# A change to a kernel

A Trainium2 kernel in Tile. Each change is traced through the code before it is run; then its result is given, and at the end why.

## The inputs

From the reference program:

~~~python
D_MODEL = 1024
BATCH = 1
SEQ = 256
DEPTH = 1
HEAD_DIM = 64
N_HEADS_MOBA = 8
N_HEADS_SB = 8
MOBA_WIDTH = N_HEADS_MOBA * HEAD_DIM
SB_WIDTH = N_HEADS_SB * HEAD_DIM
N_BRANCHES = 2
IN_WIDTH = 3 * MOBA_WIDTH + 3 * SB_WIDTH + N_BRANCHES * D_MODEL
MOBA_BLOCK = 256
MOBA_TOPK = 3
MOBA_Q_CHUNK = 16
SB_Q_BLOCK = 128
D_FF = 2816
CONV_WIDTH = 3
REL_BUCKETS = 32
REL_MAX_DIST = 128
NORM_EPS = 1e-6
NEG_INF = -1e30
DEPTH_2 = 2
CHUNK = 64
ROPE_THETA = 10000.0
EPS = 1e-6
Q_BLOCK = 128
DSA_Q_BLOCK = 32
A_HEADS = D_MODEL // (4 * HEAD_DIM)
A_VDIM = 2 * HEAD_DIM
B_HEADS = D_MODEL // (2 * HEAD_DIM)
IDX_HEADS = 8
IDX_DIM = 32
TOPK_MAX = 256
C_HEADS = D_MODEL // HEAD_DIM
C_LEFT_CHUNKS = 8
MAX_REL = 256
REL_TABLE = MAX_REL + CHUNK
MIX_WIDTH = A_HEADS * A_VDIM + B_HEADS * HEAD_DIM
EVEN_PROJ = sum(EVEN_SIZES)
EVEN_SPLITS = [sum(EVEN_SIZES[:i + 1]) for i in range(len(EVEN_SIZES) - 1)]
_drawn_inputs = setup_inputs
def setup_inputs(seed=0):
    out = dict(first_inputs(seed))
    for name, value in second_inputs(seed + 1).items():
        if name != "x":
            out[name + "_2"] = value
    return out
def setup_inputs(seed=0):
    import zlib
    import numpy as np
    out = dict(_drawn_inputs(seed))
    spreads = {}
    factors = {'even_subln_2': 52.358, 'odd_rel_bias_2': 6.353, 'b_conv': 2.82, 'norm_g_2': 3.088}
    for name, (base, spread) in spreads.items():
        noise = np.random.default_rng([zlib.crc32(name.encode()), seed]).standard_normal(out[name].shape)
        drawn = base * np.exp(spread * noise) if base else spread * noise
        out[name] = __import__('jax').numpy.asarray(drawn.astype(out[name].dtype))
    for name, factor in factors.items():
        out[name] = (out[name] * factor).astype(out[name].dtype)
    return out
~~~

## The kernel

This version passes the check below. Parts that the changes do not touch are left out, as marked.

~~~python
import math
from contextlib import ExitStack
import numpy as np
import concourse.bass as bass
import concourse.tile as tile
from concourse import mybir
F32 = mybir.dt.float32
F32R = mybir.dt.float32r
AF = mybir.ActivationFunctionType
ALU = mybir.AluOpType
AX = mybir.AxisListType
S = 256
# ... lines 13 to 31 left out
def u_cols(name, srcs, k=8):
    subs = []
    w = sum(x[2] for x in srcs)
    for i in range(0, k, 2):
        dmas, off = [], 0
        for src, c0, cw in srcs:
            s = src[i * 128:(i + 2) * 128, c0:c0 + cw].rearrange("(a p) n -> p a n", p=128)
            dmas.append((off, cw, w, s))
            off += cw
        subs.append(Sub(dmas, 2 * w, [(i + a, 0, a * w, w) for a in range(2)]))
    return Unit(name, subs)
# ... lines 43 to 48 left out
class Builder:
    def __init__(self, ctx, tc, a, out):
# ... lines 51 to 53 left out
        pp = ctx.enter_context(tc.tile_pool(name="ps", bufs=1, space=bass.MemoryType.PSUM))
# ... lines 55 to 60 left out
        self.F = T([128, NF * 1024], F32, "F")
# ... lines 62 to 68 left out
        self.mod = T([128, 48], F32, "mod")
# ... lines 70 to 72 left out
        self.PS = pp.tile([128, 8, 512], F32, name="PS")
# ... lines 74 to 82 left out
    def f(self, i, n=1):
        return self.F[:, i * 1024:(i + n) * 1024]
    def h(self, i):
        return self.F[:, i * 512:(i + 1) * 512]
    def bank(self, b):
        return self.PS[:, b, :]
# ... lines 89 to 97 left out
    def trbank(self):
        self.trb ^= 1
        return 6 + self.trb
    def split(self, H, L, src, engine="act"):
        nc = self.nc
        if engine == "act":
            nc.scalar.activation(H, src, AF.Copy)
# ... lines 105 to 112 left out
    def issue(self):
        if self.dmapos >= len(self.stream):
            return
        kind, e = self.stream[self.dmapos]
        r = self.raw[self.dmapos % NRAW]
        self.dmapos += 1
        if kind == "ada":
            self.nc.sync.dma_start(r, self.a["w_adaT"][e * 128:(e + 1) * 128, :])
            return
        for off, cw, w, src in e.dmas:
            k = e.n // w
            dst = r[:, :e.n].rearrange("p (a n) -> p a n", a=k)[:, :, off:off + cw]
            self.nc.sync.dma_start(dst, src)
    def prep_one(self):
        kind, e = self.stream[self.pos]
        r = self.raw[self.pos % NRAW]
        self.pos += 1
        if kind == "ada":
            self.nc.vector.tensor_tensor_reduce(r, r, self.cb, 1.0, self.vec[:, V_BADA + e:V_BADA + e + 1],
                                                ALU.mult, ALU.add, self.mod[:, e:e + 1])
# ... lines 133 to 137 left out
    def pump(self, limit=None):
        while self.pos < len(self.stream):
            if self.stream[self.pos][0] == "sub" and self.hl - self.released >= NB:
                break
            if limit is not None:
# ... lines 143 to 146 left out
    def use(self, t, sub, lhs, out, first, last):
# ... lines 148 to 153 left out
        for kt in kts:
            xH, xL = lhs(kt)
            ps = [q for q in sub.parts if q[0] == kt]
            for _, n, off, w in ps:
# ... lines 158 to 162 left out
            for _, n, off, w in ps:
# ... lines 164 to 183 left out
    def tick(self):
# ... lines 185 to 187 left out
        while self.side and self.credit >= 1:
            self.credit -= 1
            self.side.pop(0)()
# ... lines 191 to 194 left out
    def drain(self):
        self.flush_due()
        while self.side:
            self.side.pop(0)()
            self.flush_due()
    def zip_steps(self, units, run):
        n = len(units)
        for i in range(n + 2):
            if i >= 2:
                run(1, units[i - 2])
            if i < n:
                run(0, units[i])
    def rstd(self, ss, out, eps, scale=None):
        nc = self.nc
        tot = self.s1()
        nc.vector.scalar_tensor_tensor(tot, ss[:, 0:1], eps, ss[:, 1:2], op0=ALU.add, op1=ALU.add)
        nc.gpsimd.tensor_tensor(out, tot, self.mhalf[:, 0:1], op=ALU.pow)
    def sumsq_x(self, t):
        nc = self.nc
        ss = self.s1(2)
        for i in range(2):
            nc.scalar.activation(self.junk, self.x[:, t, i * 512:(i + 1) * 512], AF.Square,
                                 scale=1.0 / 32, accum_out=ss[:, i:i + 1])
# ... lines 218 to 220 left out
    def pre_T(self, t, src, g):
        nc = self.nc
        banks = []
        for b in range(2):
            ps = self.bank(self.trbank())
# ... lines 226 to 229 left out
            for c in range(4):
                kt = b * 4 + c
                nc.scalar.activation(self.XT[:, 0, t, kt, :], ps[:, c * 128:(c + 1) * 128], AF.Identity,
                                     scale=g[:, kt:kt + 1])
            for c in range(4):
                kt = b * 4 + c
                nc.vector.scalar_tensor_tensor(self.XT[:, 1, t, kt, :], ps[:, c * 128:(c + 1) * 128],
                                               g[:, kt:kt + 1], self.XT[:, 0, t, kt, :].bitcast(F32),
                                               op0=ALU.mult, op1=ALU.subtract)
# ... lines 239 to 242 left out
    def postnorm2(self, t, banks, half, gslot, yslot):
# ... lines 244 to 247 left out
        def sq(n):
            nc.scalar.activation(self.junk, self.bank(banks[n]), AF.Square, scale=sc, accum_out=ss[:, n:n + 1])
        def mul(n):
            c = slice(n * 512, (n + 1) * 512)
            nc.vector.tensor_tensor(yg[:, c], self.bank(banks[n]), self.f(gslot)[:, c], op=ALU.mult)
# ... lines 253 to 257 left out
        for n in range(2):
            c = slice(n * 512, (n + 1) * 512)
            nc.vector.scalar_tensor_tensor(self.x[:, t, c], yg[:, c], r, self.x[:, t, c], op0=ALU.mult, op1=ALU.add)
    def boundary2(self, t, banks, half, gpre, delay, yslot):
        self.postnorm2(t, banks, half, 0, yslot)
        if gpre is None:
# ... lines 264 to 267 left out
        self.next_pre(t, gpre, delay)
    def next_pre(self, t, gpre, delay):
# ... lines 270 to 272 left out
        self.later(delay, lambda: self.pre_T(t, self.x[:, t, :], g))
        self.prenorm2(t, g)
    def gain(self, src_row):
        self.nc.gpsimd.dma_start(self.f(0), src_row.to_broadcast([128, 1024]))
    def tr_hidden(self, hid, nchunk, slot):
        nc = self.nc
        ps = self.bank(self.trbank())
# ... lines 280 to 290 left out
    def ffn_units(self, name, wg, c0, wu, c1, wd):
        us = []
        for j in range(5):
            us.append(("G", j, u_cols(f"{name}G{j}", [(wg, c0 + j * 512, 512)])))
            us.append(("U", j, u_cols(f"{name}U{j}", [(wu, c1 + j * 512, 512)])))
            if j:
                us.append(("D", j - 1, u_rows(f"{name}D{j - 1}", wd, (j - 1) * 512, 4, (j - 1) * 4)))
        us.append(("T", 5, u_cols(f"{name}T", [(wg, c0 + 2560, 256), (wu, c1 + 2560, 256)])))
        us.append(("D", 4, u_rows(f"{name}D4", wd, 2048, 4, 16)))
        us.append(("D", 5, u_rows(f"{name}D5", wd, 2560, 2, 20)))
        return us
    def ffn2(self, us, grow, half, gpre):
# ... lines 303 to 305 left out
        def run(t, e):
# ... lines 307 to 319 left out
            if kind == "G":
                nc.scalar.activation(sg, ps, AF.Silu, scale=r)
            elif kind == "U":
                nc.vector.scalar_tensor_tensor(hid, ps, r, sg, op0=ALU.mult, op1=ALU.mult)
                self.later(2, lambda: self.tr_hidden(hid, 4, slot))
            else:
                nc.scalar.activation(sg[:, :256], ps[:, :256], AF.Silu, scale=r)
                nc.vector.scalar_tensor_tensor(hid[:, :256], ps[:, 256:], r, sg[:, :256], op0=ALU.mult,
                                               op1=ALU.mult)
                self.later(2, lambda: self.tr_hidden(hid, 2, slot))
        self.zip_steps(us, run)
    def conv(self, t, src, ch, n, ub, out, after=None):
        nc = self.nc
        ps = self.bank(self.trbank())
# ... lines 334 to 340 left out
        nc.scalar.activation(u[:, :, 2:], ps[:, :n * 128].rearrange("p (c s) -> p c s", c=n), AF.Copy)
# ... lines 342 to 344 left out
        for c in range(n):
            o = out[:, c * 128:(c + 1) * 128]
            nc.scalar.activation(o, u[:, c, 2:130], AF.Identity, scale=wc(2, c),
                                 bias=self.vec[:, V_BC + ch + c:V_BC + ch + c + 1])
        for k in (1, 0):
            for c in range(n):
                o = out[:, c * 128:(c + 1) * 128]
                nc.vector.scalar_tensor_tensor(o, u[:, c, k:k + 128], wc(k, c), o, op0=ALU.mult, op1=ALU.add)
    def ffn1(self, us):
        nc = self.nc
        nc.gpsimd.dma_start(self.f(0), self.a["g_final"].to_broadcast([128, 1024]))
        def finish(t, j, n, cv, cg):
            nc.scalar.activation(cg, cg, AF.Gelu_apprx_tanh)
            nc.vector.tensor_tensor(cg, cg, cv, op=ALU.mult)
# ... lines 359 to 361 left out
        def run(t, e):
# ... lines 363 to 372 left out
            ev = self.h(4 + (1 if kind == "U" else 0))
            cv, cg = self.h(6 + t), self.h(8 + t)
            nc.scalar.activation(ev, ps, AF.Copy)
            if kind == "G":
                self.later(1, lambda: self.conv(t, ev, j * 4, 4, self.f(6), cv))
            elif kind == "U":
                def go():
                    self.conv(t, ev, 22 + j * 4, 4, self.f(7), cg)
                    finish(t, j, 4, cv, cg)
                self.later(1, go)
            else:
                def go2():
                    self.conv(t, ev[:, :256], 20, 2, self.f(6), cv[:, :256])
                    self.conv(t, ev[:, 256:], 42, 2, self.f(7), cg[:, :256])
                    finish(t, j, 2, cv[:, :256], cg[:, :256])
                self.later(1, go2)
        self.zip_steps(us, run)
    def boundary_final(self, t, bk):
        nc = self.nc
        tmp = self.f(2 + t)
        for n in range(2):
            nc.vector.tensor_tensor(tmp[:, n * 512:(n + 1) * 512], self.bank(bk[n]),
                                    self.f(1)[:, n * 512:(n + 1) * 512], op=ALU.mult)
        nc.vector.tensor_tensor(self.x[:, t, :], self.x[:, t, :], tmp, op=ALU.add)
# ... lines 397 to 399 left out
        nc.vector.scalar_tensor_tensor(self.x[:, t, :], self.x[:, t, :], r, self.f(0), op0=ALU.mult,
                                       op1=ALU.mult)
        self.next_pre(t, 0, 4)
    def tr_split(self, src, ncol, H, L):
        nc = self.nc
        ps = self.bank(self.trbank())
# ... lines 406 to 411 left out
    def k_views(self, slots):
        return [self.R[s].rearrange("p (c s) -> p c s", c=4) for s in slots]
    def attn_pu(self, t, q, k, v, hs, ocol, bias, mode, lamn=None, dst=None, fslot=1):
# ... lines 415 to 419 left out
        def ps_of(i):
            return self.PS[:, 2 + i % 2, (i // 2) * W:(i // 2 + 1) * W]
# ... lines 422 to 428 left out
        def soft():
            mx = self.s1(4)
            sm = st[0] = self.s1(4)
            for i in (0, 2, 1, 3):
                nc.vector.tensor_tensor_reduce(sf[:, i, :], ps_of(i), bias(i), 1.0, -3.0e38, ALU.add, ALU.max,
                                               mx[:, i:i + 1])
            nc.vector.tensor_scalar(mx, mx, -1.0, None, op0=ALU.mult)
            for i in (0, 2, 1, 3):
                nc.scalar.activation(sf[:, i, :], sf[:, i, :], AF.Exp, bias=mx[:, i:i + 1],
                                     accum_out=sm[:, i:i + 1])
        def comb():
            r = self.s1(4)
            nc.vector.reciprocal(r, st[0])
            for i in (0, 1):
                rl = self.s1()
                nc.vector.tensor_scalar(rl, r[:, 2 * i + 1:2 * i + 2], lamn, None, op0=ALU.mult)
                nc.vector.tensor_scalar(sf[:, 2 * i + 1, :], sf[:, 2 * i + 1, :], rl, None, op0=ALU.mult)
                nc.vector.scalar_tensor_tensor(sf[:, 2 * i, :], sf[:, 2 * i, :], r[:, 2 * i:2 * i + 1],
                                               sf[:, 2 * i + 1, :], op0=ALU.mult, op1=ALU.add)
        def scale():
            r = self.s1(4)
            nc.vector.reciprocal(r, st[0])
            for i in range(4):
                nc.vector.tensor_scalar(sf[:, i, :], sf[:, i, :], r[:, i:i + 1], None, op0=ALU.mult)
# ... lines 453 to 455 left out
        def tr():
            for kt in range(t + 1):
                ps = self.bank(self.trbank())
                for m, i in enumerate(rows):
                    nc.tensor.transpose(ps[:, m * 128:(m + 1) * 128], sf[:, i, kt * 128:(kt + 1) * 128], self.ident)
                R = self.R[10 + (kt if t else self.trb)]
                pt[kt] = R
                self.split(R[:, :nh * 128], R[:, 512:512 + nh * 128], ps[:, :nh * 128])
        def pv_diff():
            o = self.bank(4 + t)
            for m in range(nh):
                oc = ocol + m * 128
                for kt in range(t + 1):
                    R = pt[kt]
                    x = (R[:, m * 128:(m + 1) * 128], R[:, 512 + m * 128:512 + (m + 1) * 128])
                    self.mm3(o[:, oc:oc + 128], x, [y[:, oc:oc + 128] for y in v(kt)], kt == 0, kt == t)
        def pv():
            self.ob ^= 1
            o = self.bank(4 + self.ob)
            for m in range(2):
                oc = ocol + m * 128
                for kt in range(t + 1):
                    R = pt[kt]
                    x = [R[:, i * 512 + m * 256:i * 512 + (m + 1) * 256] for i in range(2)]
                    w = [y[:, oc:oc + 128] for y in v(kt)]
                    self.mm3(o[:, m * 256:(m + 1) * 256], w, x, kt == 0, kt == t)
            o4 = o.rearrange("p (m h s) -> p m h s", m=2, h=2)
            d = dst.rearrange("p (c s) -> p c s", s=128)[:, hs // 2:hs // 2 + 2, :]
            nc.scalar.activation(d[0:64], o4[0:64, :, 0, :], AF.Copy)
            nc.vector.tensor_copy(d[64:128], o4[64:128, :, 1, :])
        if mode == "diff":
            return [qk, lambda: (soft(), comb()), tr, pv_diff]
        return [qk, lambda: (soft(), scale()), tr, pv]
    def pipeline(self, pus):
        out = []
        n = len(pus)
        for i in range(n + 2):
            if i < n:
                out.append(pus[i][0])
            if 0 <= i - 1 < n:
                out.append(pus[i - 1][2])
            if i < n:
                out.append(pus[i][1])
            if 0 <= i - 1 < n:
                out.append(pus[i - 1][3])
        return out
    def o_split(self, t, o, kt0):
        self.split(self.XT[:, 0, t, kt0:kt0 + 4, :], self.XT[:, 1, t, kt0:kt0 + 4, :],
                   o.rearrange("p (c s) -> p c s", c=4))
    def o_T(self, t, o, kt0):
        self.tr_split(o, 4, self.XT[:, 0, t, kt0:kt0 + 4, :], self.XT[:, 1, t, kt0:kt0 + 4, :])
    def split_v(self, ps, r, slot, w=512):
        nc = self.nc
        R = self.R[slot]
        H, L = R[:, :w], R[:, 512:512 + w]
        if r is None:
            self.split(H, L, ps)
        else:
            nc.scalar.activation(H, ps, AF.Identity, scale=r)
            nc.vector.scalar_tensor_tensor(L, ps, r, H.bitcast(F32), op0=ALU.mult, op1=ALU.subtract)
    def v_of(self, slots):
        return lambda kt: (self.R[slots[kt]][:, :512], self.R[slots[kt]][:, 512:])
    def block1(self):
# ... lines 519 to 547 stand in the diff
            for t in range(2):
                bias = lambda i, t=t, g=g: self.f(6 + g).rearrange("p (i w) -> p i w", i=4)[
                    :, i, (0 if t else 128):256]
                pus.append(self.attn_pu(t, qa[t], ka, self.v_of(va), g * 4, g * 256, bias, "soft", dst=oa[t],
                                        fslot=1 + len(pus) % 2))
        tasks = self.pipeline(pus)
# ... lines 554 to 569 stand in the diff
                    self.drain()
                self.split_v(self.bank(b), None, vb[t])
                if t == 1:
                    self.later(1, lambda: self.side.extend(self.sb_tasks(qb, kb, vb)))
            else:
# ... lines 575 to 581 stand in the diff
            for s in (3, 6):
                nc.scalar.activation(self.f(s + t), self.f(s + t), AF.Sigmoid)
        ybk = {0: ((0, 1), (2, 3)), 1: ((4, 5), (0, 1))}
        def runy(t, e):
            kind, u = e
            bk = ybk[t][kind == "ys"]
            slot = (10 if kind == "ya" else 2) + t
            self.mm(t, u, self.lhsR(slot), lambda n: self.bank(bk[n]), 0, 3)
            g = self.f((3 if kind == "ya" else 6) + t)
            for n in range(2):
                gn = g[:, n * 512:(n + 1) * 512]
                nc.vector.tensor_tensor(gn, self.bank(bk[n]), gn, op=ALU.mult)
            if kind == "ys":
                nc.vector.tensor_tensor(g, g, self.f(3 + t), op=ALU.add)
                self.later(3, lambda: (
                    self.tr_split(g[:, :512], 4, self.XT[:, 0, t, 0:4, :], self.XT[:, 1, t, 0:4, :]),
                    self.tr_split(g[:, 512:], 4, self.XT[:, 0, t, 4:8, :], self.XT[:, 1, t, 4:8, :])))
        self.zip_steps([("ya", us["ya"]), ("ys", us["ys"])], runy)
        self.col_to_row(16, self.f(1))
        def runo(t, e):
            kind, u = e
            bk = (2, 3) if t == 0 else (4, 5)
            self.mm(t, u, lhs[t], lambda n: self.bank(bk[n]), 0, 7)
            if kind == "o1":
                self.boundary_mix1(t, bk)
        self.zip_steps([("o0", us["o0"]), ("o1", us["o1"])], runo)
        self.later(6, lambda: self.col_to_row(40, self.f(1)))
        self.ffn1(self.b1f)
    def keep(self, n):
        r = self.kept[:, self.kp:self.kp + n]
        self.kp += n
        return r
    def col_to_row(self, c0, dst):
        nc = self.nc
        for b in range(2):
            ps = self.bank(self.trbank())
            for c in range(4):
                nc.tensor.transpose(ps[:, c * 128:(c + 1) * 128],
                                    self.mod[:, c0 + b * 4 + c:c0 + b * 4 + c + 1].to_broadcast([128, 128]),
                                    self.ident)
            nc.scalar.activation(dst[:, b * 512:(b + 1) * 512], ps, AF.Copy)
    def boundary_mix1(self, t, bk):
        nc = self.nc
        tmp = self.f(3 + t)
        for n in range(2):
            nc.vector.tensor_tensor(tmp[:, n * 512:(n + 1) * 512], self.bank(bk[n]),
                                    self.f(1)[:, n * 512:(n + 1) * 512], op=ALU.mult)
        nc.vector.tensor_tensor(self.x[:, t, :], self.x[:, t, :], tmp, op=ALU.add)
        ss = self.sumsq_x(t)
        r = self.s1()
        self.rstd(ss, r, EPS)
        nc.scalar.activation(tmp, self.x[:, t, :], AF.Identity, scale=r)
        if t == 0:
            nc.vector.scalar_tensor_tensor(self.sc[:, 8:16], self.mod[:, 32:40], 1.0,
                                           self.vec[:, V_GFFN:V_GFFN + 8], op0=ALU.add, op1=ALU.mult)
        def go():
            for b in range(2):
                ps = self.bank(self.trbank())
                for c in range(4):
                    kt = b * 4 + c
                    nc.tensor.transpose(ps[:, c * 128:(c + 1) * 128], tmp[:, kt * 128:(kt + 1) * 128], self.ident)
                m = self.h(12 + t * 2 + b)
                for c in range(4):
                    kt = b * 4 + c
                    nc.vector.tensor_scalar(m[:, c * 128:(c + 1) * 128], ps[:, c * 128:(c + 1) * 128],
                                            self.sc[:, 8 + kt:9 + kt], self.mod[:, 24 + kt:25 + kt], op0=ALU.mult,
                                            op1=ALU.add)
# ... lines 649 to 658 stand in the diff
        if rope is not None:
            rope(ev)
        if kind == "q":
            H, L = self.q_views(slots[t])
        else:
            H, L = [y[:, :, t * 128:(t + 1) * 128] for y in self.k_views(slots)]
        self.later(delay, lambda: self.tr_split(ev, 4, H, L))
    def sb_tasks(self, q, k, v):
        nc = self.nc
        kv = self.k_views(k)
        qv = self.k_views(q)
        z = self.PS[:, 2:4, 0:384]
        A = self.f(1)[:, :768].rearrange("p (h w) -> p h w", h=2)
        sp = self.f(2)[:, :768].rearrange("p (h w) -> p h w", h=2)
        R3 = lambda i: self.R[i][:, :768].rearrange("p (h w) -> p h w", h=2)
        sH, sL, aH, aL = R3(2), R3(3), R3(4), R3(5)
        vv = self.v_of(v)
        def diag(x):
            for c in (0, 256):
                nc.gpsimd.affine_select(out=x[:, :, c:c + 128], in_=x[:, :, c:c + 128], pattern=[[0, 2], [1, 128]],
                                        compare_op=ALU.is_gt, fill=0.0, base=0, channel_multiplier=-1)
        def pu(p):
            def qk():
                for j in range(2):
                    p0 = j * 64
                    o = self.bank(2 + j)
                    for kt, c, w in ((0, 0, 256), (1, 256, 128)):
                        kk = [y[p0:p0 + 64, p, kt * 128:(kt + 1) * 128] for y in kv]
                        self.mm3(o[:, c:c + w], kk, [y[p0:p0 + 64, p, kt * 128:256] for y in qv], kt == 0, False)
            def s1():
                nc.scalar.activation(A, z, AF.Abs)
                nc.scalar.activation(A, A, AF.Exp, scale=-1.0)
                nc.scalar.activation(A, A, AF.Ln, bias=1.0)
                nc.vector.scalar_tensor_tensor(sp, z, 0.0, A, op0=ALU.max, op1=ALU.add)
                diag(sp)
                self.split(sH, sL, sp)
            def acc():
                for j in range(2):
                    o = self.bank(2 + j)
                    for y in (sH, sL):
                        nc.tensor.matmul(o[:, 0:384], lhsT=self.tri, rhs=y[:, j, :], start=False, stop=False,
                                         skip_group_check=True)
                    for y in (sH, sL):
                        nc.tensor.matmul(o[:, 128:256], lhsT=self.ones, rhs=y[:, j, 256:384], start=False,
                                         stop=y is sL, skip_group_check=True)
            def s2():
                nc.scalar.activation(A, z, AF.Exp)
                diag(A)
                self.split(aH, aL, A)
            def pv():
                self.ob ^= 1
                o = self.bank(4 + self.ob)
                o3 = o.rearrange("p (h s) -> p h s", h=2)
                c = p * 128
                w0, w1 = [[y[:, c:c + 128] for y in vv(kt)] for kt in range(2)]
                x0 = [y[:, :, 0:256] for y in (aH, aL)]
                x1 = [y[:, :, 256:384] for y in (aH, aL)]
                self.mm3(o3, w0, x0, True, False)
                self.mm3(o3[:, :, 128:256], w1, x1, False, True)
                d = self.f(5).rearrange("p (t c s) -> p t c s", t=2, c=4)[:, :, p, :]
                o4 = o.rearrange("p (h t s) -> p h t s", h=2, t=2)
                nc.scalar.activation(d[0:64], o4[0:64, 0], AF.Copy)
# ... lines 721 to 738 left out
    def odd(self, us, grow, gpre):
# ... lines 740 to 753 left out
        def pus(half, t):
            out = []
            for g in range(2):
                bias = lambda i, g=g: self.f(6 + g).rearrange("p (i w) -> p i w", i=4)[:, i, (0 if t else 128):256]
                out.append(self.attn_pu(t, q[half][t], k[half], self.v_of(v[half]), g * 4, g * 256, bias, "soft",
                                        dst=o[half][t], fslot=1 + g))
            return out
        def run(t, e):
# ... lines 762 to 764 left out
            if kind == "q":
                if t not in r8:
                    r8[t] = self.keep(1)
                    nc.vector.tensor_scalar(r8[t], rs[t], 0.125, None, op0=ALU.mult)
                self.evac_qk(t, b, "q", q[half], 6 + t, r8[t])
            elif kind == "k":
                self.evac_qk(t, b, "k", k[half], 8 + t, rs[t])
            else:
                if half and t == 0:
                    self.drain()
                self.split_v(self.bank(b), rs[t], v[half][t])
# ... lines 776 to 785 left out
        for half in range(2):
            for kind in "qkv":
                seq.append((kind, half, us[kind + str(half)]))
        self.mixer_tail(seq, run, us, gpre, (4, 1))
    def mixer_tail(self, seq, run, us, gpre, yslots):
        self.zip_steps(seq, run)
        def wo(t):
            bk = (0, 1) if t == 0 else (2, 3)
            for n in ("o0", "o1"):
                self.mm(t, us[n], self.lhsX(t), lambda n: self.bank(bk[n]), 0, 7)
            self.boundary2(t, bk, False, gpre, 6 if t == 0 else 4, yslots[t])
        self.flush_due()
        while len(self.side) > self.left:
            self.side.pop(0)()
# ... lines 800 to 802 left out
    def even(self, us, grow, gpre):
# ... lines 804 to 815 left out
        def rope(t, ev, nh, dim, scr):
            hd = dim // 2
            c0, s0 = (C_COS, C_SIN) if dim == 64 else (C_COS3, C_SIN3)
            co = self.cst[:, c0 + t * dim:c0 + (t + 1) * dim][:, None, :].to_broadcast([128, nh, dim])
            si = self.cst[:, s0 + t * dim:s0 + (t + 1) * dim].rearrange("p (two d) -> p two d", two=2)
            si = si[:, None, :, :].to_broadcast([128, nh, 2, hd])
            e3 = ev.rearrange("p (h d) -> p h d", h=nh)
            e4 = ev.rearrange("p (h two d) -> p h two d", h=nh, two=2)
            s = scr[:, :nh * dim]
            nc.vector.tensor_tensor(s.rearrange("p (h two d) -> p h two d", h=nh, two=2), e4[:, :, ::-1, :], si,
                                    op=ALU.mult)
            nc.vector.tensor_tensor(e3, e3, co, op=ALU.mult)
            nc.vector.tensor_tensor(ev, ev, s, op=ALU.add)
        def idx_evac(t, b):
            xi = self.h(6 + t)[:, :512]
            nc.scalar.activation(xi[:, :296], self.bank(b)[:, :296], AF.Identity, scale=rs[t])
            nc.vector.tensor_scalar(wi[:, t * 8:t * 8 + 8], xi[:, 288:296], 1.0 / 16, None, op0=ALU.mult)
            rope(t, xi[:, :288], 9, 32, self.h(8 + t))
            nc.vector.tensor_copy(xi[:, 288:384].rearrange("p (c d) -> p c d", c=3),
                                  xi[:, 256:288][:, None, :].to_broadcast([128, 3, 32]))
# ... lines 836 to 838 left out
        def score_tasks(t):
# ... lines 840 to 853 left out
            def wsum():
                s = acc[t]
                cmv = self.cm[:, 256 - W:256]
                for hh in range(8):
                    g, c = hh % 4, hh // 4
                    nc.vector.scalar_tensor_tensor(s, rel[:, g, c], wi[:, t * 8 + hh:t * 8 + hh + 1],
                                                   cmv if hh == 0 else s, op0=ALU.mult, op1=ALU.add)
            def top(n):
                for _ in range(n):
# ... lines 863 to 865 left out
            def mask():
                nc.vector.tensor_scalar(acc[t], acc[t], -2.0e38, NEG, op0=ALU.is_gt, op1=ALU.mult)
            return [qk, relu, wsum] + [lambda: top(2)] * 4 + [mask]
        def soft_pus(t):
            out = []
            for g in range(2):
                out.append(self.attn_pu(t, bq[t], bk_, self.v_of(bv), g * 4, g * 256, lambda i: acc[t], "soft",
                                        dst=ob[t], fslot=1 + g))
# ... lines 874 to 881 left out
        def diff_norm(t):
# ... lines 883 to 887 left out
            nc.vector.tensor_scalar(ss, ss, 1.0 / 128, EPS, op0=ALU.mult, op1=ALU.add)
            nc.gpsimd.tensor_tensor(r, ss, self.mhalf, op=ALU.pow)
            for m in range(4):
                nc.vector.scalar_tensor_tensor(oa[t][:, m * 128:(m + 1) * 128], ps[:, m * 128:(m + 1) * 128],
                                               r[:, m:m + 1], self.subln, op0=ALU.mult, op1=ALU.mult)
        def run(t, e):
# ... lines 894 to 897 left out
            rp = lambda ev: rope(t, ev, 8, 64, scr)
            if kind == "i":
                r8[t] = self.keep(1)
                nc.vector.tensor_scalar(r8[t], rs[t], 0.125, None, op0=ALU.mult)
# ... lines 902 to 904 left out
            elif kind in ("bq", "aq"):
                self.evac_qk(t, b, "q", bq if kind == "bq" else aq, 6 + t, r8[t], rp, 3)
            elif kind in ("bk", "ak"):
                self.evac_qk(t, b, "k", bk_ if kind == "bk" else ak, 8 + t, rs[t], rp, 3)
            elif kind == "bv":
                self.split_v(self.bank(b), rs[t], bv[t])
# ... lines 911 to 913 left out
            else:
                if t == 0:
                    self.drain()
                self.split_v(self.bank(b), rs[t], av[t])
                ts = self.pipeline(diff_pus(t)) + [lambda: diff_norm(t)]
                ts += [lambda: self.o_split(t, ob[t], 4), lambda: self.o_T(t, oa[t], 0)]
                self.side.extend(ts)
                self.left = len(ts)
        seq = [(n, us[n]) for n in ("i", "bq", "bk", "bv", "aq", "ak", "av")]
        self.mixer_tail(seq, run, us, gpre, (3, 4))
    def tables(self):
        nc, a = self.nc, self.a
        oh = self.F[0:32, 5 * 1024:5 * 1024 + 384]
        rel = self.F[0:32, 5 * 1024 + 384:5 * 1024 + 392]
        exch = self.F[:, 5 * 1024 + 776:5 * 1024 + 904]
        nc.gpsimd.dma_start(exch, a["exch"])
        nc.gpsimd.dma_start(oh, a["onehot"])
        nc.gpsimd.dma_start(rel, a["rel_biasT"])
        ps = self.PS[0:8, 6, 0:384]
        nc.tensor.matmul(ps, lhsT=rel, rhs=oh, start=True, stop=True)
        rrow = self.F[0:8, 5 * 1024 + 392:5 * 1024 + 776]
        nc.vector.tensor_copy(rrow, ps)
        nc.vector.memset(rrow[:, 256:384], NEG)
        scr = self.dram.tile([8, 384], F32, name="relrows")
        nc.gpsimd.dma_start(scr, rrow)
        for g in range(2):
            fg = self.f(6 + g)
            nc.gpsimd.dma_start(fg.rearrange("p (i w) -> p i w", i=4),
                                bass.AP(tensor=scr.tensor, offset=scr.offset + g * 4 * 384,
                                        ap=[[1, 128], [384, 4], [1, 256]]))
            for i in range(2):
                b = self.bank(self.trbank())
                nc.tensor.matmul(b, lhsT=exch, rhs=fg[:, i * 512:(i + 1) * 512], start=True, stop=True)
                nc.scalar.activation(fg[:, i * 512:(i + 1) * 512], b, AF.Copy)
        nc.vector.tensor_copy(self.tri, self.cst[:, C_TRI:C_TRI + 128])
    def lam(self):
        nc = self.nc
        lam_in, sub_in = self.h(10)[:, 0:256], self.h(10)[:, 256:384]
        nc.gpsimd.dma_start(lam_in, self.a["even_lambda"].to_broadcast([128, 256]))
        nc.gpsimd.dma_start(sub_in, self.a["even_subln"].to_broadcast([128, 128]))
        l2 = self.keep(2)
        for i in range(2):
            nc.vector.tensor_tensor_reduce(lam_in[:, i * 128:i * 128 + 64], lam_in[:, i * 128:i * 128 + 64],
                                           lam_in[:, i * 128 + 64:i * 128 + 128], 1.0, 0.0, ALU.mult, ALU.add,
                                           l2[:, i:i + 1])
        nc.scalar.activation(l2, l2, AF.Exp)
        self.lamn = self.keep(1)
        nc.vector.scalar_tensor_tensor(self.lamn, l2[:, 1:2], -(0.8 - 0.6 * math.exp(-0.3 * 0)), l2[:, 0:1],
                                       op0=ALU.add, op1=ALU.subtract)
        nc.vector.tensor_scalar(self.subln, sub_in, 1.0 - (0.8 - 0.6 * math.exp(0.0)), None, op0=ALU.mult)
    def build(self):
        nc, a = self.nc, self.a
        tc = self.tc
        T = self.ctx.enter_context(tc.tile_pool(name="sb2", bufs=1))
        self.mhalf = T.tile([128, 4], F32, name="mhalf")
        self.kept = T.tile([128, 96], F32, name="kept")
        self.kp = 0
        self.rsb = T.tile([128, 4], F32, name="rsb")
        self.rsi = 0
        self.rs = {}
        self.tail = T.tile([128, 44, 2], F32, name="tail")
        self.subln = T.tile([128, 128], F32, name="subln")
        self.cb = self.f(0)
        w_in = a["w_in"]
# ... lines 978 to 989 stand in the diff
        b1["o1"] = u_rows("o1", a["w_out"], 512, 4, 4)
        self.b1u = b1
        self.b1f = self.ffn_units("f", a["w_up"], 0, a["w_up"], FF, a["w_down"])
        st = self.stream
        def add(u, ada=()):
            for i, s in enumerate(u.subs):
                st.append(("sub", s))
                if i < len(ada):
                    st.append(("ada", ada[i]))
        for kt in range(8):
            st.append(("ada", kt))
# ... lines 1001 to 1008 stand in the diff
        for l in range(2):
            for i in range(2):
                ff[l, i] = self.ffn_units(f"l{l}{i}", a["ffn_wg"][l, i], 0, a["ffn_wu"][l, i], 0, a["ffn_wd"][l, i])
        ew, ow = a["even_w_in"], a["odd_w_in"]
        ev = {"i": u_cols("i", [(ew, 3072, 296)])}
        for i, n in enumerate(("aq", "ak", "av", "bq", "bk", "bv")):
            ev[n] = u_cols(n, [(ew, i * 512, 512)])
        od = {}
        for i, n in enumerate(("q0", "q1", "k0", "k1", "v0", "v1")):
            od[n] = u_cols(n, [(ow, i * 512, 512)])
        for d, w in ((ev, a["even_w_out"]), (od, a["odd_w_out"])):
            d["o0"] = u_rows("o0", w, 0, 4, 0)
            d["o1"] = u_rows("o1", w, 512, 4, 4)
        for l, (d, order) in enumerate(((ev, ("i", "bq", "bk", "bv", "aq", "ak", "av", "o0", "o1")),
                                        (od, ("q0", "k0", "v0", "q1", "k1", "v1", "o0", "o1")))):
            for _, _, u in ff[l, 0]:
                add(u)
            for n in order:
# ... lines 1027 to 1035 stand in the diff
        for _ in range(NRAW):
            self.issue()
        nc.vector.memset(self.mhalf, -0.5)
# ... lines 1039 to 1061 stand in the diff
        self.ffn2(ff[0, 0], row(0, 1), True, 1)
        self.even(ev, row(0, 3), 2)
        self.ffn2(ff[0, 1], row(0, 5), True, 3)
        self.ffn2(ff[1, 0], row(1, 1), True, 4)
        self.odd(od, row(1, 3), 5)
        self.ffn2(ff[1, 1], row(1, 5), True, None)
def _consts():
    c = np.zeros((128, C_N), np.float32)
    c[:, C_ID:C_ID + 128] = np.eye(128, dtype=np.float32)
    i = np.arange(128)
    c[:, C_TRI:C_TRI + 128] = -(i[:, None] >= i[None, :]).astype(np.float32)
    for dim, cc, cs in ((64, C_COS, C_SIN), (32, C_COS3, C_SIN3)):
        inv = np.float32(10000.0) ** (-np.arange(0, dim, 2, dtype=np.float32) / np.float32(dim))
        ang = np.arange(S, dtype=np.float32)[:, None] * inv[None, :].astype(np.float32)
        co, si = np.cos(ang).astype(np.float32), np.sin(ang).astype(np.float32)
        co, si = np.concatenate([co, co], 1), np.concatenate([-si, si], 1)
        for t in range(2):
            c[:, cc + t * dim:cc + (t + 1) * dim] = co[t * 128:(t + 1) * 128]
            c[:, cs + t * dim:cs + (t + 1) * dim] = si[t * 128:(t + 1) * 128]
    oh = np.zeros((32, 384), np.float32)
    for i in range(256):
        n = 255 - i
        if n < 16:
            b = n
        else:
            v = np.log(np.float32(n) / np.float32(16)) / np.float32(math.log(8)) * np.float32(16)
            b = min(16 + int(v), 31)
        oh[b, i] = 1.0
    return c, oh
def _layout(inp):
    g = lambda n: np.asarray(inp[n])
    col = lambda v: np.ascontiguousarray(v.reshape(-1, 128).T)
    ng = g("norm_g_2")
    vecs = [col(g("b_ada")[0]), col(g("g_mix")[0]), col(g("g_ffn")[0])]
    vecs += [col(ng[l, i]) for l in range(2) for i in (0, 2, 4)]
    vecs += [col(g("w_conv")[0, k]) for k in range(3)] + [col(g("b_conv")[0])]
    consts, oh = _consts()
    rel = g("odd_rel_bias_2")[0]
    rel = np.concatenate([rel[:, ::-1], np.zeros((16, 64), rel.dtype)], 1)
    rel = np.lib.stride_tricks.as_strided(rel[:, 128:], (16, 128, 256), (rel.strides[0], -rel.strides[1], rel.strides[1]))
    rel = rel.transpose(1, 0, 2)
    d = {
        "x": g("x")[0], "c": g("c"), "w_adaT": g("w_ada")[0].T, "vecs": np.concatenate(vecs, 1),
        "consts": consts, "onehot": oh, "exch": np.ascontiguousarray(np.eye(128, dtype=np.float32)[::-1]), "rel_biasT": g("rel_bias").T, "odd_rel": rel,
        "w_in": g("w_in")[0], "w_br_moba": g("w_br_moba")[0], "w_br_sb": g("w_br_sb")[0], "w_out": g("w_out")[0],
        "w_up": g("w_up")[0], "w_down": g("w_down")[0], "g_final": g("g_final")[None, :],
        "norm_g": ng.reshape(12, D), "ffn_wg": g("ffn_wg_2"), "ffn_wu": g("ffn_wu_2"), "ffn_wd": g("ffn_wd_2"),
        "even_w_in": g("even_w_in_2")[0], "even_w_out": g("even_w_out_2")[0],
        "even_lambda": g("even_lambda_2")[0].reshape(1, 256), "even_subln": g("even_subln_2")[0][None, :],
        "odd_w_in": g("odd_w_in_2")[0], "odd_w_out": g("odd_w_out_2")[0],
    }
    return {k: np.ascontiguousarray(v) for k, v in d.items()}
def kernel(**inputs):
    import concourse.bacc as bacc
    from concourse.bass_utils import run_bass_kernel_spmd
    nc = bacc.Bacc("TRN2", target_bir_lowering=False, num_devices=1)
    arrays = _layout(inputs)
    a = {k: nc.dram_tensor(k, v.shape, mybir.dt.from_np(v.dtype), kind="ExternalInput").ap()
         for k, v in arrays.items()}
    out = nc.dram_tensor("out_0_dram", (S, D), F32, kind="ExternalOutput").ap()
    with tile.TileContext(nc) as tc, ExitStack() as ctx:
# ... lines 1123 to 1125 left out
~~~

## The check

Each version is built for the chip and then run in the instruction-level simulator with its race detector on. The run must end, and the outputs must be finite and agree with the reference within bounds. A version can fail by a data race, a semaphore race, a deadlock, NaN or inf, wrong values, a read of memory that it has not written, or a refusal by the build. The simulator fills memory that was never written with NaN and refuses most reads of bytes that still belong to an earlier tile. Tile gives a tile its slot at its first write; tiles of one tag take their slots in the order in which the code first writes them, while other ready work may be reordered; a deadlock over slots is found when the kernel is built.

## Change 1, to the kernel above

~~~diff
--- before.py
+++ after.py
@@ -519,29 +519,31 @@
         nc, a = self.nc, self.a
         us = self.b1u
         lhs = [self.lhsX(0), self.lhsX(1)]
-        xhT = [self.f(3).rearrange("p (k s) -> p k s", k=8), self.f(4).rearrange("p (k s) -> p k s", k=8)]
+        xhT = self.f(3, 2).rearrange("p (k t s) -> p k t s", k=8, t=2)
         for kt in range(8):
             self.pump(2)
             s = self.sc[:, kt:kt + 1]
             nc.vector.scalar_tensor_tensor(s, self.mod[:, 8 + kt:9 + kt], 1.0,
                                            self.vec[:, V_GMIX + kt:V_GMIX + kt + 1], op0=ALU.add, op1=ALU.mult)
             tmp = self.h(4 + kt % 2)[:, :256].rearrange("p (t s) -> p t s", t=2)
-            for t in range(2):
-                nc.vector.tensor_scalar(tmp[:, t, :], xhT[t][:, kt, :], s, self.mod[:, kt:kt + 1], op0=ALU.mult,
-                                        op1=ALU.add)
+            nc.scalar.activation(tmp, xhT[:, kt], AF.Identity, scale=s, bias=self.mod[:, kt:kt + 1])
             self.split(self.XT[:, 0, :, kt, :], self.XT[:, 1, :, kt, :], tmp)
             self.pump(2)
             for sub in us["S"][kt].subs:
                 for t in range(2):
                     self.use(t, sub, lhs[t], lambda n, t=t: self.bank(2 * n + t), 0, 7)
+        qa, ka, va = (0, 1), (2, 3), (4, 5)
+        qb, kb, vb = (6, 7), (8, 9), (0, 1)
+        self.evac_qk(0, 0, "q", qa, 6, scale=0.125)
+        self.evac_qk(0, 6, "k", qb, 2, scale=0.125, eng="dve")
+        self.evac_qk(1, 1, "q", qa, 7, scale=0.125)
+        self.evac_qk(1, 7, "k", qb, 3, scale=0.125, eng="dve")
+        for t in range(2):
+            self.evac_qk(t, 2 + t, "k", ka, 8 + t)
+            self.split_v(self.bank(4 + t), None, va[t])
         self.tables()
         self.auto = True
         self.pump()
-        qa, ka, va = (0, 1), (2, 3), (4, 5)
-        for t in range(2):
-            self.evac_qk(t, 0 + t, "q", qa, 6 + t, scale=0.125)
-            self.evac_qk(t, 2 + t, "k", ka, 8 + t)
-            self.split_v(self.bank(4 + t), None, va[t])
         pus = []
         oa = [self.h(10), self.h(11)]
         for g in range(2):
@@ -554,16 +556,13 @@
         for t in range(2):
             tasks.append(lambda t=t: self.split(self.R[10 + t][:, :512], self.R[10 + t][:, 512:], oa[t]))
         self.later(2, lambda: self.side.extend(tasks))
-        qb, kb, vb = (6, 7), (8, 9), (0, 1)
         def run(t, e):
             kind, u = e
             if kind == "vb":
                 pass
             b = self.mmbank()
             self.mm(t, u, lhs[t], lambda n: self.bank(b), 0, 7)
-            if kind == "qb":
-                self.evac_qk(t, b, "k", qb, 6 + t, scale=0.125)
-            elif kind == "kb":
+            if kind == "kb":
                 self.evac_qk(t, b, "k", kb, 8 + t)
             elif kind == "vb":
                 if t == 0:
@@ -575,7 +574,7 @@
                 i = int(kind[1])
                 dst = self.f((3, 6)[i // 2] + t)[:, (i % 2) * 512:(i % 2 + 1) * 512]
                 nc.scalar.activation(dst, self.bank(b), AF.Copy)
-        self.zip_steps([(n, us[n]) for n in ("qb", "kb", "vb", "g0", "g1", "g2", "g3")], run)
+        self.zip_steps([(n, us[n]) for n in ("kb", "vb", "g0", "g1", "g2", "g3")], run)
         self.drain()
         gt = self.f(0)
         for t in range(2):
@@ -649,10 +648,12 @@
                 self.split(self.XT[:, 0, t, b * 4:b * 4 + 4, :], self.XT[:, 1, t, b * 4:b * 4 + 4, :],
                            m.rearrange("p (c s) -> p c s", c=4))
         self.later(5, go)
-    def evac_qk(self, t, b, kind, slots, hslot, r=None, rope=None, delay=1, scale=1.0):
+    def evac_qk(self, t, b, kind, slots, hslot, r=None, rope=None, delay=1, scale=1.0, eng="act"):
         nc = self.nc
         ev = self.h(hslot)
-        if r is None:
+        if eng == "dve":
+            nc.vector.tensor_scalar(ev, self.bank(b), scale, None, op0=ALU.mult)
+        elif r is None:
             nc.scalar.activation(ev, self.bank(b), AF.Copy, scale=scale)
         else:
             nc.scalar.activation(ev, self.bank(b), AF.Identity, scale=r)
@@ -978,12 +979,12 @@
         b1 = {"S": []}
         for kt in range(8):
             subs = []
-            for c0, w in ((0, 1024), (1024, 512)):
+            for c0, w in ((0, 1024), (1024, 1024)):
                 src = w_in[kt * 128:(kt + 1) * 128, c0:c0 + w].rearrange("(a p) n -> p a n", p=128)
                 subs.append(Sub([(0, w, w, src)], w, [(kt, c0 // 512 + i, i * 512, 512) for i in range(w // 512)]))
             b1["S"].append(Unit(f"S{kt}", subs))
-        for i, n in enumerate(("qb", "kb", "vb", "g0", "g1", "g2", "g3")):
-            b1[n] = u_cols(n, [(w_in, 1536 + i * 512, 512)])
+        for i, n in enumerate(("kb", "vb", "g0", "g1", "g2", "g3")):
+            b1[n] = u_cols(n, [(w_in, 2048 + i * 512, 512)])
         b1["ya"] = u_rows("ya", a["w_br_moba"], 0, 4, 0)
         b1["ys"] = u_rows("ys", a["w_br_sb"], 0, 4, 0)
         b1["o0"] = u_rows("o0", a["w_out"], 0, 4, 0)
@@ -1001,8 +1002,8 @@
             st.append(("ada", 8 + kt))
             add(b1["S"][kt])
         ada = list(range(16, 48))
-        for n in ("qb", "kb", "vb", "g0", "g1", "g2", "g3", "ya", "ys", "o0", "o1"):
-            add(b1[n], [ada.pop(0) for _ in range(min(3, len(ada)))])
+        for n in ("kb", "vb", "g0", "g1", "g2", "g3", "ya", "ys", "o0", "o1"):
+            add(b1[n], [ada.pop(0) for _ in range(min(4, len(ada)))])
         for _, _, u in self.b1f:
             add(u)
         ff = {}
@@ -1027,9 +1028,11 @@
                 add(d[n])
             for _, _, u in ff[l, 1]:
                 add(u)
+        crow = self.F[0:1, 7 * 1024:8 * 1024]
+        one = self.F[0:1, 6 * 1024:6 * 1024 + 128]
+        nc.scalar.dma_start(crow, a["c"])
         for t in range(2):
             nc.sync.dma_start(self.x[:, t, :], a["x"][t * 128:(t + 1) * 128, :])
-        nc.sync.dma_start(self.cb, a["c"].to_broadcast([128, 1024]))
         nc.scalar.dma_start(self.ident, a["consts"][:, C_ID:C_ID + 128])
         nc.scalar.dma_start(self.vec, a["vecs"])
         nc.gpsimd.dma_start(self.cst[:, 128:], a["consts"][:, 128:])
@@ -1039,23 +1042,24 @@
         nc.vector.memset(self.ones.bitcast(F32), -1.0)
         nc.vector.memset(self.cm, 0.0)
         nc.vector.memset(self.cm[0:64, 192:256], NEG)
-        nc.scalar.activation(self.cb, self.cb, AF.Silu)
+        nc.vector.memset(one, 1.0)
+        for i in range(2):
+            nc.tensor.matmul(self.bank(i), lhsT=one, rhs=crow[:, i * 512:(i + 1) * 512], start=True, stop=True)
+        xhT = self.f(3, 2).rearrange("p (k t s) -> p k t s", k=8, t=2)
         for t in range(2):
             ss = self.sumsq_x(t)
             r = self.s1()
             self.rstd(ss, r, EPS)
             xh = self.f(1 + t)
             nc.scalar.activation(xh, self.x[:, t, :], AF.Identity, scale=r)
+            if t == 0:
+                nc.scalar.activation(self.cb.rearrange("p (b n) -> p b n", b=2), self.PS[:, 0:2, :], AF.Silu)
             for b in range(2):
-                ps = self.bank(self.trbank())
+                ps = self.bank(2 + 2 * t + b)
                 for c in range(4):
                     nc.tensor.transpose(ps[:, c * 128:(c + 1) * 128],
                                         xh[:, (b * 4 + c) * 128:(b * 4 + c + 1) * 128], self.ident)
-                dst = self.f(3 + t)[:, b * 512:(b + 1) * 512]
-                if b:
-                    nc.vector.tensor_copy(dst, ps)
-                else:
-                    nc.scalar.activation(dst, ps, AF.Copy)
+                nc.scalar.activation(xhT[:, b * 4:b * 4 + 4, t, :], ps.rearrange("p (c s) -> p c s", c=4), AF.Copy)
         self.block1()
         ng = a["norm_g"]
         row = lambda l, i: ng[l * 6 + i:l * 6 + i + 1, :]
~~~

### Trace

1. Hunks in order.
- `block1` head: `xhT` becomes one `[128,8,2,128]` view of `f(3,2)`. One ScalarE affine replaces two VectorE ones.
- The S units accumulate four column groups, in banks `2*n+t`.
- Evacuation moves ahead of `tables()`, and qb is evacuated from banks 6 and 7 into `h(2)`/`h(3)`.
- `run` and its unit list lose "qb".
- `evac_qk` gains a VectorE path.
- `build`: the second S sub widens to 1024, kb..g3 start at column 2048, and the ada quota is 4.
- c is loaded as one row in `f(7)`, with `one` in `f(6)`. K=1 matmuls broadcast it into banks 0 and 1, and Silu goes to `cb`.
- Transposes move to banks 2..5.

2. Who writes `cb` before its first reader? `nc.scalar.dma_start(crow, a["c"])` fills F[0:1, 7168:8192], and `nc.vector.memset(one, 1.0)` fills F[0:1, 6144:6272]. Matmul i has lhsT [1,128] and rhs [1,512], so its output is [128,512] fp32, exactly one bank. K=1 on partition 0 is legal, and `tables` already runs fp32 matmuls with K=32. Silu reads `PS[:, 0:2, :]` as [128,2,512] and writes `cb` as [128,2,512]. The first ada reduction is in the first `pump(2)` of `block1`, traced later. Only `issue()` runs earlier, and it starts DMAs into `raw`. Each row of the product is 1.0*c, so `cb` holds silu(c) on every partition, as before. The bytes are written under that name first.

3. Does the new `xhT` layout match? t=0, b=0 transposes into bank 2, b=1 into bank 3; t=1 uses 4 and 5. Each copy writes `xhT[:, b*4:b*4+4, t, :]`, [128,4,128], from a bank viewed [128,4,128]. All k 0..7 and t 0..1 are written. `block1` rebuilds the same view and reads `xhT[:, kt]`, [128,2,128], into a tmp of that shape. Scale `s` and bias `mod[:, kt]` are [128,1] pointers; the Trainium skill gives ACTIVATE as func(scale*in+bias), the arithmetic of the removed tensor_scalar. `h(4)`/`h(5)` overlay xh of t=1 in `f(2)`, but its transposes are traced earlier and Tile orders that reuse.

4. Is any bank shared by two groups in the S loop? Sub one gives n=0,1, banks 0..3; sub two has c0//512=2, so n=2,3, banks 4..7. Each output is 512 fp32, a full bank, so no group's start clears another's bits, by the zero-region rule of the Trainium skill's PSUM page. At kt=0, 3 and 7 the same eight banks continue. No `trbank()` call stands in this loop's printed lines, and no transpose has yet been queued with `later`. Banks 0 and 1 (c) and 2..5 (xh) have readers traced before the first S matmul.

5. Can banks 6 and 7 be reused before qb is read? The qb evacuations are `evac_qk(0, 6, ...)` and `evac_qk(1, 7, ...)`. Each traces its VectorE read at once; only `tr_split` is delayed. `tables()` then writes `PS[0:8, 6, 0:384]` and calls `trbank()`, after both reads in trace order, so Tile makes those writes wait. VectorE may read one PSUM tensor; `tensor_scalar` with 0.125 has one input.

6. Do the scratch halves survive until their transposes? qa uses `h(6)`,`h(7)`, ka `h(8)`,`h(9)`, qb `h(2)`,`h(3)`, which lie in f(3), f(4) and f(1). `tables` writes f(5), f(6), f(7): disjoint. The first attention unit has fslot=1, which suggests f(1), where qb waits. The transposes are queued with delay 1, the attention tasks with `later(2, ...)` afterwards, so the transposes are traced first. qb keeps kind "k" and slots (6,7), giving the layout that `self.k_views(q)` expects in `sb_tasks`.

7. With qb gone, does `drain()` at vb t=0 still find the attention tasks? `zip_steps` now runs kb t0, vb t0, kb t1, g0 t0, vb t1. Only one unit precedes vb t0, and `split_v(..., vb[t])` overwrites R[0], which is qa. `drain()` calls `self.flush_due()` before it pops `self.side`, so it finds the attention tasks whatever a delay counts. The tick body is left out, yet `boundary_mix1` uses `later(5, go)` to write XT for t=1. After o1 t1 come only G0 t0 and U0 t0 before G0 t1 reads that XT. Five units would be too late there, so ticks must be finer than units. Two ticks then pass within kb t0 or, at the latest, vb t0's own four subs. Drain empties the pipeline before `split_v`, and before g2 overwrites f(6)/f(7).

8. sb tasks: queued at vb t1, after kb t1's evacuation and its transpose; qb was transposed far earlier. R[6], R[7] are not among the attention slots 0..5, 10, 11.

9. Columns: the S second source is 1024..2048, so n=3 is 1536..2048, the old qb. kb is 2048 and g3 ends at 2048+6*512=5120, equal to IN_WIDTH. Sub width 1024 equals the first sub's and the raw row that `cb` multiplies, so no buffer grows.

10. Are all 32 ada columns still scheduled? Six column units have four subs each, taking 16..39; ya takes 40..43, ys 44..47. That needs four subs in a row unit. `u_rows` is left out, but its outputs are 1024 wide (o0 feeds two banks) and raw rows are 1024, so each of the four row tiles fills one sub. First readers: `col_to_row(16)` after ys, mod 32..39 at o1, 24..31 in `go`, 40..47 afterwards. All come later than their preparation, and the preparations, which read `cb`, come earlier than the `f(0)` overwrite in `ffn1`.

11. Parity: four `trbank()` calls left the prologue, an even number, so `self.trb` starts alike. `R[10 + self.trb]` alternation is unaffected by that removal.

12. Weighing: every place closes. The riskiest new access is the S accumulation in banks 6 and 7, closed by the evacuations traced ahead of `self.tables()`. Next is the earlier drain, closed by the `self.flush_due()` that `drain()` calls first. The remaining risk lies in left-out helpers. The forecast is that the version passes.

Verdict before the run: it passes the check (chance of passing: 88 in 100).

### Result

The version passed the check.

## Why change 1 passed

A near version produced NaN or inf:

~~~text
NonfiniteError: dt.float32@PS_110_set+1024:[[4096, 128], [512, 2], [1, 384]]_acted has 1204 nonfinite elements, 1.2247721354166665%
~~~

From that version to this one:

~~~diff
--- before.py
+++ after.py
@@ -536,7 +536,7 @@
         qb, kb, vb = (6, 7), (8, 9), (0, 1)
         self.evac_qk(0, 0, "q", qa, 6, scale=0.125)
-        self.evac_qk(0, 6, "k", qb, 10, scale=0.125, eng="dve")
+        self.evac_qk(0, 6, "k", qb, 2, scale=0.125, eng="dve")
         self.evac_qk(1, 1, "q", qa, 7, scale=0.125)
-        self.evac_qk(1, 7, "k", qb, 11, scale=0.125, eng="dve")
+        self.evac_qk(1, 7, "k", qb, 3, scale=0.125, eng="dve")
         for t in range(2):
             self.evac_qk(t, 2 + t, "k", ka, 8 + t)
~~~

The easiest place to break is the wait between evacuating qb and transposing it. `evac_qk` fills `self.h(hslot)` at once but queues its reader with `self.later(delay, lambda: self.tr_split(ev, 4, H, L))`, and `self.tables()` is traced in between. No printed line of `tables()` flushes that queue. `tables()` writes F from 5 * 1024 up to 5 * 1024 + 904 (`oh`, `rel`, `rrow`, `exch`) and all of f(6) and f(7).

Slots 2 and 3 of `self.evac_qk(0, 6, "k", qb, 2, scale=0.125, eng="dve")` and its twin are the halves of f(1), columns 1024 to 2047, which `tables()` never touches.

The near version used slots 10 and 11, columns 5120 to 6143. There the tables land on qb before its transposes. Among them is `nc.vector.memset(rrow[:, 256:384], NEG)`; NEG's value is not printed. Tile orders these writes, so nothing races: the transposes read the tables.

The message's view, offset 1024 with [512, 2] and [1, 384], is z, `self.PS[:, 2:4, 0:384]`, and 1204 of 98304 values are 1.2248%. The bad qb likely made scores so large that an activation reading z gave nonfinite values; which activation, Abs or Exp, is not named.

The rule comes from the code: a scratch half must stay untouched until its delayed transpose is traced.

On a chip. No chip run of this version is shown, and a pass in the simulator leaves that open.

The trace in hindsight. The forecast was right. Step 6 decided it: qb's halves lie in f(1), while "`tables` writes f(5), f(6), f(7): disjoint". The near version's failure is exactly that overlap.

Step 6 guessed that fslot=1 means f(1), since those lines are left out. Step 7 inferred the tick size from `later(5, go)`, and step 10 inferred four subs per row unit from output widths. The pass settles in the simulator that the attention tasks finish before `split_v` overwrites R[0], and that the ada columns arrive in time; it does not show the tick size itself.

To carry over. When an evacuation with a delayed transpose is moved ahead of a setup routine, compare its scratch columns with every column range that routine writes before the delayed read is traced.
